# A change to a kernel

A Trainium2 kernel in raw Bass. Each change is traced through the code before it is run; then its result is given, and at the end why.

## The inputs

From the reference program:

~~~python
D_MODEL = 1024
BATCH = 1
SEQ = 256
DEPTH = 2
GRID_W = 64
CTX_LEN = 256
EPS = 1e-6
NEG_INF = -1e30
D_A = 1024
K_A = 3
N_HEADS = 8
N_KV = 2
HEAD_DIM = 128
GROUP = N_HEADS // N_KV
Q_W = N_HEADS * HEAD_DIM
KV_W = N_KV * HEAD_DIM
WINDOW = 128
BLOCK = 128
ROPE_THETA = 10000.0
D_C = 1024
K_C = 4
LRU_BLOCKS = 8
LRU_BS = D_C // LRU_BLOCKS
LRU_C = 8.0
D_D = 1024
K_D = 31
N_BRANCH = 4
D_FF = -(-8 * D_MODEL // (3 * 256)) * 256
SPLIT_SIZES = (D_A, D_A, D_A, Q_W, KV_W, KV_W, D_C, D_C, D_D, D_D, N_BRANCH * D_MODEL)
N_IN = 3 * D_A + Q_W + 2 * KV_W + 2 * D_C + 2 * D_D + N_BRANCH * D_MODEL
kernel_name = 'hybrid_parallel_dit_block'
_drawn_inputs = setup_inputs
def setup_inputs(seed: int = 0) -> dict:
    key = jax.random.key(seed)
    ks = iter(jax.random.split(key, 40))
    f32 = jnp.float32
    def nrm(shape, scale):
        return jax.random.normal(next(ks), shape, f32) * scale
    u = jax.random.uniform(next(ks), (DEPTH, 2, D_C), f32, 0.9, 0.999)
    s = u ** (1.0 / LRU_C)
    lam = jnp.log(s) - jnp.log1p(-s)
    return {
        'x': nrm((BATCH, SEQ, D_MODEL), 1.0),
        'c': nrm((BATCH, D_MODEL), 1.0),
        'ctx': nrm((BATCH, CTX_LEN, D_MODEL), 1.0),
        'c_ctx': nrm((D_MODEL,), 1.0),
        'w_mod': nrm((DEPTH, D_MODEL, 6 * D_MODEL), 0.5 * D_MODEL ** -0.5),
        'b_mod': nrm((DEPTH, 6 * D_MODEL), 0.02),
        'g_mix': 1.0 + nrm((DEPTH, D_MODEL), 0.02),
        'w_in': nrm((DEPTH, D_MODEL, N_IN), D_MODEL ** -0.5),
        'conv_a': nrm((DEPTH, K_A, D_A), K_A ** -0.5),
        'sink': nrm((DEPTH, N_HEADS), 0.5),
        'conv_c': nrm((DEPTH, K_C, D_C), K_C ** -0.5),
        'conv_c_b': nrm((DEPTH, D_C), 0.02),
        'lru_wa': nrm((DEPTH, 2, LRU_BLOCKS, LRU_BS, LRU_BS), LRU_BS ** -0.5),
        'lru_ba': nrm((DEPTH, 2, D_C), 0.02),
        'lru_wx': nrm((DEPTH, 2, LRU_BLOCKS, LRU_BS, LRU_BS), LRU_BS ** -0.5),
        'lru_bx': nrm((DEPTH, 2, D_C), 0.02),
        'lru_lam': lam,
        'conv_d': nrm((DEPTH, K_D, D_D), K_D ** -0.5),
        'conv_d_b': nrm((DEPTH, D_D), 0.02),
        'ln_d_g': 1.0 + nrm((DEPTH, D_D), 0.02),
        'ln_d_b': nrm((DEPTH, D_D), 0.02),
        'w_a_out': nrm((DEPTH, D_A, D_MODEL), D_A ** -0.5),
        'w_b_out': nrm((DEPTH, Q_W, D_MODEL), Q_W ** -0.5),
        'w_c_out': nrm((DEPTH, D_C, D_MODEL), D_C ** -0.5),
        'w_d_out': nrm((DEPTH, D_D, D_MODEL), D_D ** -0.5),
        'w_out': nrm((DEPTH, D_MODEL, D_MODEL), D_MODEL ** -0.5),
        'g_ffn': 1.0 + nrm((DEPTH, D_MODEL), 0.02),
        'w_ffn_in': nrm((DEPTH, D_MODEL, 2 * D_FF), D_MODEL ** -0.5),
        'w_ffn_out': nrm((DEPTH, D_FF, D_MODEL), D_FF ** -0.5),
        'g_final': 1.0 + nrm((D_MODEL,), 0.02),
    }
def setup_inputs(seed=0):
    import zlib
    import numpy as np
    out = dict(_drawn_inputs(seed))
    spreads = {}
    factors = {'g_mix': 3.714,
     'sink': 8.0,
     'lru_ba': 48.656,
     'lru_bx': 37.798,
     'conv_d_b': 38.489,
     'ln_d_g': 64.0,
     'ln_d_b': 64.0,
     'g_ffn': 7.502,
     'g_final': 8.419,
     'conv_c_b': 3.563}
    for name, (base, spread) in spreads.items():
        noise = np.random.default_rng([zlib.crc32(name.encode()), seed]).standard_normal(out[name].shape)
        drawn = base * np.exp(spread * noise) if base else spread * noise
        out[name] = jnp.asarray(drawn.astype(out[name].dtype))
    for name, factor in factors.items():
        out[name] = (out[name] * factor).astype(out[name].dtype)
    return out
~~~

## The kernel

This version passes the check below. Parts that the changes do not touch are left out, as marked.

~~~python
from contextlib import ExitStack
import numpy as np
import concourse.bass as bass
from concourse import mybir
P = 128
F32 = mybir.dt.float32
F32R = mybir.dt.float32r
ALU = mybir.AluOpType
ACT = mybir.ActivationFunctionType
AX = mybir.AxisListType
ds = bass.ds
DEPTH = 2
D = 1024
KC = D // P
NX = 256
NC = 256
NT = NX + NC
HEADS, KVH, HD = 8, 2, 128
# ... lines 19 to 28 left out
HALF = SLAB // 2
SHORT = FF_PARTS[-1] * P
LAST_OUT = f"ff_out{len(FF_PARTS) - 1}"
# ... lines 32 to 35 left out
UNIT_AT = {at: w for w, at in enumerate((name, i) for name, lo, hi in UNIT_RUN for i in range(lo, hi))}
# ... lines 37 to 68 left out
STAGES = [("c_in", 8), ("kv", 2), ("q", 4), ("d_in", 8), ("c_out", 8), ("b_out", 8), ("a_cu", 8), ("a_b", 4),
# ... lines 70 to 72 left out
LAYER_SLABS = sum(n for _, n in STAGES)
# ... lines 74 to 81 left out
def unit_column(w, c):
    at = 0
    for lo, hi in UNIT_BATCHES:
        both = [x for x in range(lo, hi) if unit_vectors(x) == 2]
        if lo <= w < hi:
            return at + 16 * (w - lo if c == 0 else hi - lo + w - lo)
        at += 16 * (hi - lo + len(both))
# ... lines 89 to 92 left out
def pair_base(layer, stage):
    n = layer * LAYER_SLABS
    for name, k in STAGES:
        if name == stage:
            return n // 2
# ... lines 98 to 104 stand in the diff
        self.names = names.split()
        self.base = base
    def at(self, n, name):
        return n * len(self.names) + (self.base + self.names.index(name) + 1)
def build(nc, stream, modw, lruw, xT, cT, prm, rope, consts, outT):
    with ExitStack() as ctx:
# ... lines 111 to 122 left out
        S, SR = sb_and_rounded("S", KC * NT)
        G = sb("G", KC * GW)
        CD = sb("CD", KC * NT)
# ... lines 126 to 129 left out
        TMP, TMPR = sb_and_rounded("TMP", 7 * NT)
# ... lines 131 to 145 left out
        PS = ctx.enter_context(nc.psum_tensor("PS", [P, 8, 512], F32))
# ... lines 147 to 153 left out
        KT = [tmp(0), tmp(1)]
        KH = [SR[:, t * NT:(t + 1) * NT] for t in range(2)]
        KL = [TMPR[:, t * NT:(t + 1) * NT] for t in range(2)]
# ... lines 157 to 163 left out
        QH = [SR[:, (2 + s) * NT:(3 + s) * NT] for s in range(2)]
        QL = [TMPR[:, (2 + s) * NT:(3 + s) * NT] for s in range(2)]
# ... lines 166 to 178 left out
        def row(t, j, w=NT, a=0):
            return t[:, j * NT + a:j * NT + a + w] if isinstance(j, int) else t[:, ds(j * NT + a, w)]
# ... lines 181 to 201 left out
        def bank(b, w=NT, a=0):
            return PS[:, b, a:a + w]
# ... lines 204 to 216 left out
        lo_done = [[sem(f"lo_done{h}_{s}") for s in range(2)] for h in range(2)]
# ... lines 218 to 231 left out
        def stage_sems(l):
            a = {}
            def st(name, names=""):
                a[name] = Steps(sem(f"{name}_{l}"), names)
            def both(name, names, turns):
                a[name] = Steps(sem(name), names) if l == 0 else Steps(L[0][name].sem, names, turns * len(names.split()))
# ... lines 238 to 252 left out
            both("cf_a", "ru sq th", KC)
            both("cf_v", "u0 u1 u2 u3 p", KC)
            both("ci_a", "r0 r1 i0 i1 t0 t1 a0 a1", KC)
            both("ci_s", "s0 s1", KC)
            both("ci_v", "iu0 iu1 w0 w1", KC)
            both("ci_r", "b0 b1 h0 h1 rec y", KC)
            st("ci_h", "zh")
            st("ci_l", "zl")
            st("ci_p", "gates")
            st("ac_a", "c" if l else "c zh")
            st("ac_v", "c0 c1 c2" if l else "c0 c1 c2 zl")
            st("cd")
            both("bz_h", "z", KC)
            both("bz_l", "z", KC)
            both("ab_a", "z0 z1", KC // 2)
            st("ab_v", "p0 l0 l1" if l else "e0 e1 p0 p1 l0")
            for nm in ("co", "ao", "do"):
                both(f"{nm}_a", "sg", KC)
            st("bo_a", "sg")
            both("ao_v", "t", KC)
            both("do_v", "t", KC)
            st("bo_v", "s")
            again("kv_a", "c0 sw v0 v1 x0 x1 h0 h1")
            again("kv_v", "a0 a1 b0 s0 b1 s1 vl l0 l1")
            st("q_a", "sw x0 x1" if l == 0 else "sw")
            st("q_v", "a0 b0 s0 b1 s1")
            ctx_unit = l == 0
# ... lines 280 to 286 stand in the diff
            tiles = range(KC)
            again("ln_v", " ".join([f"a{k}" for k in tiles[1:]] + ["mu"] + [f"c{k}" for k in tiles] + [f"v{k}" for k in tiles[1:]]
                                + ["rstd", "n0"]
# ... lines 290 to 292 left out
            st("ln_h")
            st("ln_l")
            st("pad_v")
            st("ws_a")
            st("ws_v")
            for nm in ("wo", "fo"):
                st(f"{nm}_v", "x0")
            for f in range(len(FF_PARTS)):
                both(f"fi{f}_a", "sg zh", FF_PARTS[f])
                both(f"fi{f}_v", "p z", FF_PARTS[f])
# ... lines 303 to 312 left out
            for s in range(2):
                e.wait_ge(tile_done[s], 2 * pair_base(l, stage))
        def out_of(e, l, stage, n):
# ... lines 316 to 321 stand in the diff
            return 2 if l == 0 else 1
        @block.sync
        def _(sp):
            def load(n, s, words=SLAB):
                sp.dma_start(RAW[:, s * SLAB:s * SLAB + words], slab_of(stream, n)[:, 0:words]).then_inc(raw_loaded[s], 16)
            def load_unit(w):
# ... lines 328 to 330 left out
                elif w == 1:
# ... lines 332 to 348 left out
            for l in range(DEPTH):
# ... lines 350 to 354 left out
                sp.dma_start(CD[:, :], lruw[l]).then_inc(lru_loaded, 16)
# ... lines 356 to 372 left out
                if l == 0:
                    units = {pair_base(0, name) + i - (w == 0): w for (name, i), w in UNIT_AT.items()}
# ... lines 375 to 381 left out
            for j in range(4):
                part = slice(j * KC // 4 * NX, (j + 1) * KC // 4 * NX)
                sp.wait_ge(fin_v, 1 + NX // P + (j + 1) * KC // 4)
                sp.dma_start(outT[:, part], CD[:, part]).then_inc(out_stored, 16)
            sp.wait_ge(out_stored, 64)
        @block.gpsimd
        def _(pool):
# ... lines 389 to 440 left out
        def _(pe):
# ... lines 442 to 449 left out
            def products(s, t, z, w, k, nk=KC):
                zh, zl, at = z
# ... lines 452 to 506 left out
            def stage(l, name, ops, nk=KC, before=None, pairs=None, ready=None):
                b = pair_base(l, name)
                first, end = pairs or (0, dict(STAGES)[name] // 2)
# ... lines 510 to 646 left out
            for l in range(DEPTH):
# ... lines 648 to 654 left out
                def gates(n):
# ... lines 656 to 658 left out
                    for g in range(4):
                        last = mm(bank(4 + g), CD[:, n * NT + g * P:n * NT + (g + 1) * P], tmp(n % 2), True, True)
# ... lines 661 to 667 left out
                b = pair_base(l, "kv")
# ... lines 669 to 680 left out
                        last.then_inc(tile_done[1], 1)
                units = 3 if l == 0 else 2
                dv, da, dp = a["di_v"], a["di_a"], a["di_p"]
# ... lines 684 to 689 stand in the diff
                        mm(bank(4 + u), QH[s][:, block], KL[kv], False, False)
                        last = mm(bank(4 + u), QL[s][:, block], KH[kv], False, True)
                    else:
                        for q in range(2):
                            block, out = slice(NX + q * P, NX + (q + 1) * P), bank(6, NC, q * NC)
                            mm(out, QH[s][:, block], KH[kv][:, NX:NT], True, False)
                            mm(out, QH[s][:, block], KL[kv][:, NX:NT], False, False)
                            last = mm(out, QL[s][:, block], KH[kv][:, NX:NT], False, True)
                    last.then_inc(a["di_s"].sem, 1)
                def turn(n, u):
# ... lines 700 to 702 left out
                    last.then_inc(dp.sem, 1)
                PTHS = TMPR[:, 5 * NT:7 * NT].rearrange("p (u k t) -> p u k t", u=2, k=4)
                PTLS = PADR[:, 0:2 * NT].rearrange("p (u k t) -> p u k t", u=2, k=4)
                def weigh(n, which, kv):
                    first = which == "o01"
                    pe.wait_ge(da.sem, da.at(n, "t1" if first else "t2"))
                    out = bank(7, 2 * P, 0 if first else NX).rearrange("p (u t) -> p u t", u=2)
                    def keys(t, r):
                        return t[:, :, r] if first else t[:, 0].rearrange("p (q r) t -> p q r t", q=2)[:, :, r]
                    chunks = [(r, r if first else 2 + r) for r in range(4 if first else 2)]
                    for r, c in chunks:
                        mm(out, values(4, kv, c), keys(PTHS, r), r == 0, False)
                        mm(out, values(6, kv, c), keys(PTHS, r), False, False)
                    pe.wait_ge(a["di_l"].sem, a["di_l"].at(n, "p1" if first else "p2"))
                    for r, c in chunks:
                        last = mm(out, values(4, kv, c), keys(PTLS, r), False, r == len(chunks) - 1)
                    last.then_inc(dp.sem, 1)
# ... lines 720 to 723 left out
                pe.wait_ge(a["kv_v"].sem, a["kv_v"].at(0, "l1"))
                pe.wait_ge(a["ci_r"].sem, a["ci_r"].at(KC - 1, "h1"))
                for u in range(2):
                    scores(0, u, 0, 0)
# ... lines 728 to 739 stand in the diff
                        for done in range(done, steps):
                            t, k = divmod(done, KC)
                            if done == KC // 2:
                                second_half(b + n // 2, s)
                            last = products(s, t, H, W, k)
# ... lines 745 to 756 stand in the diff
                for s in range(2):
                    slab(b, s, [(H, W), (Z, W)], order=(1, 0) if s and l == 0 else (0, 1), halves=1)
                stage(l, "b_out", [(H, W), (Z2 if l else Z, W)], before=lambda k: pe.wait_ge(a["bz_l"].sem, a["bz_l"].at(k, "z")))
# ... lines 760 to 800 left out
        def _(act):
            def fn(out, in_, f, **kw):
                return nc.scalar.activation(out, in_, f, **kw)
            def high(m, s, halves=range(2), half=HALF):
                act.wait_ge(raw_loaded[s], 16 * m + 16)
                for h in halves:
                    x = slice(s * SLAB + h * half, s * SLAB + (h + 1) * half)
                    fn(WH[:, x], RAW[:, x], ACT.Copy).then_inc(hi_done[s], 1)
# ... lines 809 to 816 left out
            def mod_copy(q, u):
                act.wait_ge(mod_used[1], u + 1)
                fn(MROW[q % 2], bank(5 + q % 2, NX), ACT.Copy).then_inc(mod_copied, 1)
# ... lines 820 to 850 left out
            def stage_and_squares(l, name, after, nm, w):
                b, end = pair_base(l, name), (l, name) == (DEPTH - 1, STAGES[-1][0])
# ... lines 853 to 874 left out
            def unscaled_high(l, rows, shifts=False):
                a, vectors = L[l], range(seqs_of(l))
                if shifts:
                    act.wait_ge(a["mod_v"].sem, a["mod_v"].at(0, "a2" if l else "a3"))
                    for c in vectors:
                        fn(ushift(HH, c), shift_of(c), ACT.Copy).then_inc(a["un_h"].sem, 1)
# ... lines 881 to 938 left out
            for l in range(DEPTH):
# ... lines 940 to 949 left out
                ks = a["kv_a"]
                b = pair_base(l, "c_in")
                fa, fv = a["cf_a"], a["cf_v"]
                def front(n):
                    s, m = n % 2, b + n // 2
                    act.wait_ge(tile_done[s], 2 * m + 1)
                    fn(padded(n, 2), seqs(bank(2 * s), 2), ACT.Copy).then_inc(fa.sem, 1)
# ... lines 957 to 981 left out
                def z_high(n):
                    act.wait_ge(a["ci_r"].sem, a["ci_r"].at(n, "y"))
                    fn(row(ZH, n, W), lru(n, 5, W), ACT.Copy).then_inc(a["ci_h"].sem, 1)
                for n in range(KC):
# ... lines 986 to 989 left out
                    high(m + 1, s)
# ... lines 991 to 995 left out
                def swapped(source, home):
                    for q in range(4):
                        to, at = slice(32 * q, 32 * q + 32), slice(32 * (q ^ 1), 32 * (q ^ 1) + 32)
                        last = fn(PS[to, home, 0:NT].rearrange("p (t n) -> p t n", t=2), source[at, :, 0:NX], ACT.Copy)
                    return last
                b = pair_base(l, "kv")
                tiles(b, 0)
                for t in range(2):
                    fn(KR[t], bank(t), ACT.Copy).then_inc(*((slab_out[0], 1) if t else (ks.sem, 1)))
                act.wait_ge(slab_out[1], b + 1)
                high(b + 1, 0)
# ... lines 1007 to 1009 left out
                act.wait_ge(ks.sem, ks.at(0, "c0"))
                out_of(act, l, "kv", 0)
                swapped(CD[:, 4 * NT:6 * NT].rearrange("p (t n) -> p t n", t=2), 6).then_inc(ks.sem, 1)
                act.wait_ge(a["ci_l"].sem, KC - 1)
                tiles(b, 1)
                for t in range(2):
                    fn(row(SR, 4 + t), bank(2 + t), ACT.Copy).then_inc(ks.sem, 1)
                high(b + 1, 1)
                roots(KC - 1)
# ... lines 1019 to 1024 stand in the diff
                    return body
                def q_in(n, s, m):
                    qs = a["q_a"].sem
                    if n == 0:
# ... lines 1029 to 1034 stand in the diff
                            fn(row(CD, 2 * n + t, NC, NX), bank(2 * s + t, NC, NX), ACT.Copy).then_inc(qs, 1)
                b = pair_base(l, "q")
                act.wait_ge(a["kv_v"].sem, a["kv_v"].at(0, "a1"))
# ... lines 1038 to 1057 stand in the diff
                    sm = 14 * u
                    act.wait_ge(dv.sem, dv.at(n, f"n{u}"))
                    if u < 2:
                        fn(seqs(bank(4 + u), 2) if l and n == 0 else PR[u], seqs(bank(4 + u), 2), ACT.Exp, scale=SCALE, bias=SM[:, sm + 4:sm + 5],
                           accum_out=SM[:, sm + 6:sm + 7]).then_inc(da.sem, 1)
                    else:
                        for q in range(2):
                            fn(PR[0][:, q], bank(6, NC, q * NC), ACT.Exp, scale=SCALE,
                               bias=SM[:, sm + 4 + q:sm + 5 + q], accum_out=SM[:, sm + 6 + q:sm + 7 + q]).then_inc(da.sem, 1)
                    act.wait_ge(dv.sem, dv.at(n, f"f{u}"))
                    q = 2 if u == 2 else 1
                    fn(SM[:, sm + 8:sm + 8 + q], SM[:, sm + 8:sm + 8 + q], ACT.Exp).then_inc(da.sem, 1)
                tiles(b + 1, 1)
                high(b + 2, 1)
                for u in range(2):
                    probs(0, u)
                if l == 0:
                    z_high(KC - 1)
# ... lines 1076 to 1081 stand in the diff
                        if u == 2:
                            act.wait_ge(dp.sem, dp.at(n, "o01"))
                        if (n, u) == (0, 1):
                            act.wait_ge(a["ci_l"].sem, KC)
                        fn(PTH[u % 2], bank(4 + u), ACT.Copy).then_inc(da.sem, 1)
                    for u in range(2):
                        if n > 0:
# ... lines 1089 to 1094 stand in the diff
                    turned(1)
                    if units == 3:
                        turned(2)
# ... lines 1098 to 1106 stand in the diff
                        high(m + 1, s)
                b = pair_base(l, "d_in")
# ... lines 1109 to 1118 stand in the diff
                        high(m + 1, s)
                        all_out(act, l, "c_out")
                        gate("co")(n, s, m)
                        fn(row(ZH, n, W, NX), row(CD, n, W), ACT.Copy).then_inc(a["bz_h"].sem, 1)
                else:
                    stage(l, "c_out", gate("co"), some=(0, 3))
                    b = pair_base(l, "c_out") + 3
                    tiles(b, 0)
# ... lines 1127 to 1133 stand in the diff
                    gate("co")(KC - 1, 1, b)
                    high(b + 1, 1)
                stage(l, "b_out", gate("bo"))
                def a_cu(n, s, m):
                    sa, sv = a["ac_a"], a["ac_v"]
                    fn(tmp(s, 0, W), bank(2 * s, W), ACT.Copy).then_inc(sa.sem, 1)
                    if l:
                        return
                    act.wait_ge(sv.sem, sv.at(n, "c2"))
                    fn(row(ZH, n, W), tmp(2 + s, 0, W), ACT.Copy).then_inc(sa.sem, 1)
                stage(l, "a_cu", a_cu)
                def a_b(n, s, m):
                    for t in range(2):
# ... lines 1147 to 1150 left out
                        fn(row(ZH, 2 * n + t, W), bank(6 + t, W) if l else tmp(2 * s + t, 0, W), ACT.Copy).then_inc(a["ab_a"].sem, 1)
# ... lines 1152 to 1154 left out
                for k in range(KC):
                    act.wait_ge(lv.sem, lv.at(0, f"c{k}"))
                    fn(padded(k, C), seqs(row(CD, k, W), C), ACT.Square).then_inc(la.sem, 1)
# ... lines 1158 to 1166 left out
                for k in range(KC):
                    act.wait_ge(lv.sem, max(lv.at(0, f"n{k}"), lv.at(0, f"s{k - 2}") if k > 1 else 0))
                    fn(bank(5 + k % 2, W), row(CD, k, W), ACT.Sigmoid, bias=par(l, "ln_b", k)).then_inc(la.sem, 1)
# ... lines 1170 to 1188 left out
                for k in range(KC):
                    act.wait_ge(lv.sem, lv.at(0, f"s{k}"))
                    fn(row(ZH, k, W), row(CD, k, W), ACT.Copy).then_inc(a["ln_h"].sem, 1)
# ... lines 1192 to 1196 left out
                for s in range(2):
                    if s:
                        act.wait_ge(tile_done[s], 2 * b + 1)
                        for k in range(KC - 1):
                            out_of(act, l, "d_out", k)
                            fn(row(ZH, k, W), row(S, k, W), ACT.Copy).then_inc(a["ws_a"].sem, 1)
# ... lines 1203 to 1210 left out
                fn(row(ZH, KC - 1, W), row(S, KC - 1, W), ACT.Copy).then_inc(a["ws_a"].sem, 1)
# ... lines 1212 to 1220 left out
                turns = (3, 5) if l else (5, 6)
# ... lines 1222 to 1224 left out
                fn(tmp(1, 0, W), bank(7, W), ACT.Copy).then_inc(a["un_h"].sem, 1)
                if l:
                    table(ACT.Sigmoid)
                for f in range(len(FF_PARTS)):
                    fa, fv = a[f"fi{f}_a"], a[f"fi{f}_v"]
                    def ff_in(n, s, m):
                        fn(tmp(s, 0, W), bank(2 * s, W), ACT.Sigmoid).then_inc(fa.sem, 1)
                        act.wait_ge(fv.sem, fv.at(n, "z"))
                        fn(row(HH, n, W), bank(7, W), ACT.Copy).then_inc(fa.sem, 1)
                    def unscaled_in(m):
# ... lines 1235 to 1241 left out
                        fn(row(HH, 0, W), bank(7, W), ACT.Copy).then_inc(fa.sem, 1)
# ... lines 1243 to 1253 left out
        def _(dve):
            V = nc.vector
            def tt(out, x, y, op):
                return V.tensor_tensor(out, x, y, op)
# ... lines 1258 to 1261 left out
            MUL, ADD, SUB, MAX = ALU.mult, ALU.add, ALU.subtract, ALU.max
            def stage(l, name, body, some=None, opening=None):
# ... lines 1264 to 1285 left out
                else:
                    turn = b + hi == pair_base(l, LAST_OUT)
# ... lines 1288 to 1354 left out
                dve.wait_ge(lv.sem, lv.at(0, "p0"))
# ... lines 1356 to 1376 left out
            for l in range(DEPTH):
# ... lines 1378 to 1398 left out
                if l == 0:
# ... lines 1400 to 1408 left out
                    for p in range(KC // 2):
                        dve.wait_ge(mod_cols, p + 1)
                        for c in range(2):
                            tt(MOD[:, c * 48:c * 48 + 16].rearrange("p (h n) -> p h n", h=2)[:, :, 2 * p:2 * p + 2],
                               PS[:, 4, 0:32].rearrange("p (h n c) -> p c h n", h=2, c=2)[:, c, :, 2 * p:2 * p + 2],
                               par(l, "b_mod", 0, 16).rearrange("p (h n) -> p h n", h=2)[:, :, 2 * p:2 * p + 2], ADD).then_inc(mv.sem, 1)
                        dve.wait_ge(mv.sem, mv.at(0, f"m1_{p}"))
                        for c in range(2):
                            stt(AMP[:, c * KC + 2 * p:c * KC + 2 * p + 2], MOD[:, c * 48 + 8 + 2 * p:c * 48 + 10 + 2 * p], 1.0,
                                par(l, "g_mix", 2 * p, 2), ADD, MUL).then_inc(mv.sem, 1)
# ... lines 1419 to 1422 left out
                        def first_low(k, c):
                            dve.wait_ge(na, KC + 1 + 2 * k + c + 1)
                            stt(row(HL, k, NX, c * NX), row(S, k, NX, c * NX), MOD[:, c * 48 + k:c * 48 + k + 1],
                                row(HH, k, NX, c * NX).bitcast(F32), ADD, SUB).then_inc(nh, 1)
# ... lines 1427 to 1442 left out
                def norm(nm, which, shift, c_all):
# ... lines 1444 to 1453 left out
                    def lows(k):
                        for c in [c for c in range(c_all) if not on_gpsimd(k, c, c_all)]:
                            dve.wait_ge(na, KC + 1 + k * c_all + c + 1)
                            stt(row(rest, k, NX, c * NX), scratch(nm, k, c, c_all),
                                MOD[:, c * 48 + shift + k:c * 48 + shift + k + 1],
                                row(rounded, k, NX, c * NX).bitcast(F32), ADD, SUB).then_inc(nh, 1)
# ... lines 1460 to 1481 left out
                def lows(n):
                    s, m = n % 2, b + n // 2
                    for h in range(2):
                        dve.wait_ge(hi_done[s], 2 * m + (h + 1))
                        x = slice(s * SLAB + h * HALF, s * SLAB + (h + 1) * HALF)
                        tt(WL[:, x], RAW[:, x], WH[:, x].bitcast(F32), SUB).then_inc(lo_done[h][s], 1)
                def front(n):
# ... lines 1489 to 1500 left out
                    stt(padded(n, C), seqs(tmp(4, 0, W), C), 1.0 / GELU_A, seqs(bank(2 * s + 1, W), C), ADD, MUL).then_inc(fv.sem, 1)
                def gelu(n):
                    s = n % 2
                    dve.wait_ge(fa.sem, fa.at(n, "th"))
                    stt(padded(n, C), seqs(tmp(4, 0, W), C), 1.0, seqs(bank(2 * s + 1, W), C), ADD, MUL).then_inc(slab_out[s], 1)
                def weights(n):
                    for d in range(2):
                        dve.wait_ge(aa.sem, aa.at(n, f"i{d}"))
                        u, i = tmp(n % 2), lru(n, 2 * d + 1)
                        stt(seqs(i, 2), seqs(i, 2), 1.0, seqs(u, 2) if d else ctx_first(u), ADD, MUL).then_inc(av.sem, 1)
                def sums(n):
                    for d in range(2):
# ... lines 1513 to 1515 left out
                        stt(x, lru(n, 6 + d), 1.0, x, ADD, MUL).then_inc(av.sem, 1)
                def driven(n, d):
                    return bank(4 + d) if n == KC - 1 else lru(n, 2 * d + 1)
                def drives(n):
                    for d in range(2):
                        dve.wait_ge(a["ci_s"].sem, a["ci_s"].at(n, f"s{d}"))
                        dve.wait_ge(av.sem, av.at(n, f"w{d}"))
                        tt(driven(n, d), lru(n, 2 * d + 1), lru(n, 2 * d), MUL).then_inc(ar.sem, 1)
                def scans(n):
                    for d in range(2):
# ... lines 1526 to 1529 left out
                        V.tensor_tensor_scan(h, c, x, 0.0, MUL, ADD).then_inc(ar.sem, 1)
                def outputs(n):
                    dve.wait_ge(ar.sem, ar.at(n, "h1"))
                    tt(seqs(lru(n, 0, W), C), ctx_first(lru(n, 4))[:, 0:C], seqs(lru(n, 5, W), C), ADD).then_inc(ar.sem, 1)
# ... lines 1534 to 1560 left out
                def gated(which, first=False, at=0):
                    def body(n, s, m):
                        sa = a[which + "_a"]
                        dve.wait_ge(sa.sem, sa.at(n, "sg"))
                        if first:
                            tt(row(S, n, W), tmp(at + s, 0, W), bank(2 * s + 1, W), MUL).then_inc(slab_out[s], 1)
                        else:
                            sv = a[which + "_v"]
                            dve.wait_ge(slab_out[1 - s], m + (1 + s))
                            tt(bank(7, W), tmp(s, 0, W), bank(2 * s + 1, W), MUL).then_inc(sv.sem, 1)
                            dve.wait_ge(sv.sem, sv.at(n, "t"))
                            tt(row(S, n, W), row(S, n, W), bank(7, W), ADD).then_inc(slab_out[s], 1)
                    return body
                def cosines(sa, sv, n, s, out):
# ... lines 1575 to 1587 stand in the diff
                dve.wait_ge(av.sem, av.at(KC - 1, "iu1"))
                for t in range(2):
                    if t == 0:
                        dve.wait_ge(a["kv_a"].sem, a["kv_a"].at(0, "c0"))
                    else:
                        out_of(dve, l, "kv", 0)
                    tt(KT[t][:, 0:NX], KR[t][:, 0:NX], COS, MUL).then_inc(kv.sem, 1)
                turned(kv, ks, 0, 6, lambda t: KT[t][:, 0:NX])
# ... lines 1596 to 1623 stand in the diff
                    q = 2 if u == 2 else 1
                    return (SM[:, 14 * u + 2 * j:14 * u + 2 * j + q] for j in range(7))
                def maxima(n, u):
                    sink = par(l, "sink", n)
# ... lines 1628 to 1630 left out
                    mx, mm_, nm, _, es, _, _ = scalars(u)
                    dve.wait_ge(a["di_s"].sem, a["di_s"].at(n, f"s{u}"))
                    if u < 2:
                        far = bank(4 + u, P, (1 - u) * P)
                        step(tt(far, far, TRI[u], ADD), f"k{u}")
# ... lines 1636 to 1640 left out
                    ts(es, mm_, -1.0, sink, MUL, ADD).then_inc(dv.sem, 1)
                def normalised(n, u):
# ... lines 1643 to 1645 left out
                    _, _, _, dn, es, d2, rd = scalars(u)
                    dve.wait_ge(da.sem, da.at(n, f"e{u}"))
                    step(tt(d2, dn, es, ADD), f"d{u}")
# ... lines 1649 to 1667 left out
                def turned_low(n, u):
                    dve.wait_ge(da.sem, da.at(n, f"t{u}"))
                    tt(PTL[u % 2], bank(4 + u), PTH[u % 2].bitcast(F32), SUB).then_inc(a["di_l"].sem, 1)
                def d_in_slab(n, s, m):
# ... lines 1672 to 1692 left out
                    dve.wait_ge(da.sem, da.at(n, "th"))
                    stt(padded(n, C), padded(n, C), 1.0, seqs(bank(2 * s, W), C), ADD, MUL).then_inc(slab_out[s], 1)
# ... lines 1695 to 1697 left out
                def conv_d(taps):
                    sv = a["cd"].sem
                    for i, k in taps:
                        for t in range(2):
# ... lines 1702 to 1705 left out
                            if k > 0:
                                dve.wait_ge(sv, 2 * conv_order().index((i, k - 1)) + t + 1)
# ... lines 1708 to 1711 left out
                            ins.then_inc(sv, 1)
                all_out(dve, l, "c_out")
                b = pair_base(l, "c_out")
                for n in range(KC):
                    s, m = n % 2, b + n // 2
                    conv_d(conv_taps("c_out", n))
                    if n == KC - 1 and l == 0:
                        for k in range(KC):
                            dve.wait_ge(a["bz_h"].sem, a["bz_h"].at(k, "z"))
                            z_low(k, W, row(CD, k, W)).then_inc(a["bz_l"].sem, 1)
                    dve.wait_ge(tile_done[s], 2 * m + 2)
                    gated("co", first=True)(n, s, m)
                    if l:
                        dve.wait_ge(a["bz_h"].sem, a["bz_h"].at(n, "z"))
                        z_low(n, W, row(CD, n, W), NX).then_inc(a["bz_l"].sem, 1)
# ... lines 1727 to 1729 left out
                for n in range(KC):
# ... lines 1731 to 1737 left out
                    tt(part, tmp(s, 0, W), bank(2 * s + 1, W), MUL).then_inc(slab_out[s], 1)
                    conv_d(taps[-1:])
                    dve.wait_ge(slab_out[s], m + 2)
                    tt(row(S, n, W), row(S, n, W), part, ADD).then_inc(a["bo_v"].sem, 1)
# ... lines 1742 to 1744 left out
                for n in range(KC):
                    s, m = n % 2, b + n // 2
                    sa, sv, taps = a["ac_a"], a["ac_v"], conv_taps("a_cu", n)
# ... lines 1748 to 1750 left out
                    dve.wait_ge(sa.sem, sa.at(n, "c"))
# ... lines 1752 to 1754 left out
                    for k in range(TAPS_A):
                        if k == 0:
                            dve.wait_ge(slab_out[s], m + 2)
                        else:
                            dve.wait_ge(sv.sem, sv.at(n, f"c{k - 1}"))
# ... lines 1760 to 1763 left out
                        (stt(o, src, w, acc, MUL, ADD) if k else ts(o, src, w, None, MUL)).then_inc(sv.sem, 1)
                        conv_d(taps[2 + k:3 + k])
                    conv_d(taps[2 + TAPS_A:])
                    if l == 0:
                        dve.wait_ge(sa.sem, sa.at(n, "zh"))
                        z_low(n, W, tmp(2 + s, 0, W)).then_inc(sv.sem, 1)
                all_out(dve, l, "a_b")
                b = pair_base(l, "a_b")
                for n in range(KC // 2):
                    s, m = n % 2, b + n // 2
                    sa, sv, taps = a["ab_a"], a["ab_v"], conv_taps("a_b", n)
                    conv_d(taps[:3])
                    dve.wait_ge(tile_done[s], 2 * m + 2)
                    if l:
                        dve.wait_ge(a["ac_v"].sem, a["ac_v"].at(2 * n + 1, "c2"))
                        if n > 0:
                            dve.wait_ge(sv.sem, sv.at(n - 1, "l1"))
                        for t in range(2):
                            tt(bank(6 + t, W), bank(2 * s + t, W), row(S, 2 * n + t, W, NX), MUL)\
                                .then_inc(*((slab_out[s], 1) if t else (sv.sem, 1)))
                    else:
                        dve.wait_ge(a["ac_v"].sem, a["ac_v"].at(2 * n + 1, "zl"))
                        for t in range(2):
                            tt(tmp(2 * s + t, 0, W), row(ZH, 2 * n + t, W).bitcast(F32), row(ZL, 2 * n + t, W).bitcast(F32), ADD)\
                                .then_inc(sv.sem, 1)
                        for t in range(2):
                            dve.wait_ge(sv.sem, sv.at(n, f"e{t}"))
                            tt(tmp(2 * s + t, 0, W), bank(2 * s + t, W), tmp(2 * s + t, 0, W), MUL).then_inc(sv.sem, 1)
                    conv_d(taps[3:5])
                    for t in range(2):
                        dve.wait_ge(sa.sem, sa.at(n, f"z{t}"))
                        z_low(2 * n + t, W, bank(6 + t, W) if l else tmp(2 * s + t, 0, W))\
                            .then_inc(*((slab_out[s], 1) if t and l == 0 else (sv.sem, 1)))
# ... lines 1797 to 1886 left out
                def added_and_summed(name, gt, after, nm):
# ... lines 1888 to 1890 left out
                    end = KC - 1 if nm == "n2" else KC - 3
# ... lines 1892 to 1946 left out
                        dve.wait_ge(fa.sem, fa.at(n, "zh"))
# ... lines 1948 to 1969 left out
                        dve.wait_ge(fa.sem, fa.at(0, "zh"))
# ... lines 1971 to 1998 left out
    at = dict(zip(("a_b", "a_c", "a_u", "q", "k", "v", "r_g", "r_u", "d_v", "d_g", "gl"),
                  np.cumsum([0, D, D, D, D, 256, 256, D, D, D, D])))
# ... lines 2001 to 2078 left out
~~~

## The check

Each version is built for the chip and then run in the instruction-level simulator with its race detector on. The run must end, and the outputs must be finite and agree with the reference within bounds. A version can fail by a data race, a semaphore race, a deadlock, NaN or inf, wrong values, a read of memory that it has not written, or a refusal by the build. The simulator fills memory that was never written with NaN and refuses most reads of bytes that still belong to an earlier tile.

## Change 1, to the kernel above

~~~diff
--- before.py
+++ after.py
@@ -98,7 +98,8 @@
         n += k
     raise KeyError(stage)
 ATTENTION = [[("t0", 8), ("t1", 10), ("o01", 13), ("t2", 13), ("o2", 16)],
-             [("t0", 11), ("t1", 13), ("o01", 16)]]
+             [("t0", 10), ("t1", 12), ("o01", 16)]]
+LATE = 3
 class Steps:
     def __init__(self, sem, names, base=0):
         self.sem = sem
@@ -280,7 +281,8 @@
             st("di_qs")
             both("di_ql", "q", KC)
             st("di_l", "p0 p1 p2" if ctx_unit else "p0 p1")
-            st("di_a", "p0 e0 p1 e1 t0 " + ("p2a p2 e2 " if ctx_unit else "") + "t1 " + ("t2 " if ctx_unit else "") + "zh th")
+            st("di_a", "p0 e0 p1 e1 t0 " + ("p2a p2 e2 " if ctx_unit else "") + "t1 " + ("t2 " if ctx_unit else "") + "th")
+            both("di_z", "z", KC)
             st("di_v", "k0 m0 s0 n0 f0 k1 m1 s1 n1 f1 d0 r0 q0 d1 r1 q1 " + ("m2 s2 n2 f2 d2 r2 q2a q2" if ctx_unit else ""))
             st("di_s", " ".join(f"s{u}" for u in range(2 + ctx_unit)))
             st("di_p", " ".join(x for x, _ in ATTENTION[l] if x[0] in "to"))
@@ -316,6 +318,8 @@
             e.wait_ge(slab_out[n % 2], pair_base(l, stage) + n // 2 + 2)
         def swap_home(l, n):
             return 6 if l and n == 3 else 6 + n % 2
+        def head_query(l, n):
+            return bank(swap_home(l, 0), NX) if l and n == 0 else row(CD, n, NX if l else NT)
         def residual_of(name):
             return "wo" if name == "w_out" else "fo"
         def seqs_of(l):
@@ -684,6 +688,8 @@
                 def scores(n, u, kv, s):
                     if u == 0:
                         pe.wait_ge(a["di_ql"].sem, a["di_ql"].at(n, "q"))
+                    if n > 0:
+                        pe.wait_ge(a["di_l"].sem, a["di_l"].at(n - 1, f"p{u}"))
                     if u < 2:
                         block = slice(u * P, (u + 1) * P)
                         mm(bank(4 + u), QH[s][:, block], KH[kv], True, False)
@@ -728,12 +734,15 @@
                 b = pair_base(l, "d_in")
                 for n in range(HEADS):
                     kv, s = n // (HEADS // KVH), n % 2
-                    parts = list(ATTENTION[l])
+                    turns, (late, end) = list(ATTENTION[l][:-1]), ATTENTION[l][-1]
                     if n == 0:
-                        parts = [("s2", 4)] + parts if units == 3 else parts
+                        if units == 3:
+                            turns = [("s2", 4)] + turns[:2] + [(x, end - 1) for x, _ in turns[2:]]
                     else:
+                        turns = [("late", LATE)] + turns
                         for u in range(units):
                             scores(n, u, kv, s)
+                    parts = turns + [(late, end)] * (n == HEADS - 1)
                     begin(b + n // 2, s, 1)
                     done = 0
                     for x, steps in parts + [("", 2 * KC)]:
@@ -745,12 +754,16 @@
                             if k == KC - 1:
                                 last.then_inc(tile_done[s], 1)
                         done = steps
-                        if x and x[0] == "s":
+                        if x == "s2":
                             pe.wait_ge(a["q_v"].sem, a["q_v"].at(2, "s1"))
                             scores(n, 2, kv, s)
+                        elif x == "late":
+                            if n == 1 and l:
+                                pe.wait_ge(a["q_v"].sem, a["q_v"].at(2, "s1"))
+                            weigh(n - 1, late, (n - 1) // (HEADS // KVH))
                         elif x:
                             if n == 0 and x == "o01":
-                                pe.wait_ge(a["q_v"].sem, a["q_v"].at(2 if l else 3, "s1"))
+                                pe.wait_ge(a["q_v"].sem, a["q_v"].at(3, "s1"))
                             turn(n, int(x[1])) if x[0] == "t" else weigh(n, x, kv)
                 stage(l, "c_out", [(H, W), (Z, W)], before=lambda k: pe.wait_ge(a["ci_l"].sem, k + 1), pairs=(0, 3))
                 b = pair_base(l, "c_out") + 3
@@ -1019,6 +1032,10 @@
                 act.wait_ge(av.sem, av.at(KC - 1, "iu1"))
                 for t in range(2):
                     fn(KT[t][:, NX:NT], KR[t][:, NX:NT], ACT.Copy).then_inc(ks.sem, 1)
+                act.wait_ge(a["kv_v"].sem, a["kv_v"].at(0, "s1"))
+                act.wait_ge(ks.sem, ks.at(0, "x1"))
+                for t in range(2):
+                    fn(KH[t], KT[t], ACT.Copy).then_inc(ks.sem, 1)
                 def gate(which, at=0):
                     def body(n, s, m):
                         fn(tmp(at + s, 0, W), bank(2 * s, W), ACT.Sigmoid).then_inc(a[which + "_a"].sem, 1)
@@ -1029,6 +1046,8 @@
                         act.wait_ge(a["kv_v"].sem, a["kv_v"].at(0, "s1"))
                     if n > 1:
                         act.wait_ge(a["q_v"].sem, a["q_v"].at(2 if n == 3 and l else n - 2, "s1"))
+                    if n == 2 and l:
+                        act.wait_ge(a["di_ql"].sem, a["di_ql"].at(0, "q"))
                     swapped(PS[:, 2 * s:2 * s + 2, :], swap_home(l, n)).then_inc(qs, 1)
                     if l == 0:
                         for t in range(2):
@@ -1038,20 +1057,16 @@
                 dv, da, dp = a["di_v"], a["di_a"], a["di_p"]
                 units = 3 if l == 0 else 2
                 def stage_q(n, s):
-                    fn(row(SR, 2 + s, W), row(CD, n, W), ACT.Copy).then_inc(a["di_qs"].sem, 1)
+                    fn(row(SR, 2 + s, W), head_query(l, n), ACT.Copy).then_inc(a["di_qs"].sem, 1)
                 for n in range(3):
                     tiles(b + n // 2, n % 2)
                     if l:
                         high(b + n // 2 + 1, n % 2, range(1))
                     q_in(n, n % 2, b + n // 2)
-                    high(b + n // 2 + 1, n % 2, range(l, 2))
-                    if n == 0:
-                        act.wait_ge(ks.sem, ks.at(0, "x1"))
-                        for t in range(2):
-                            fn(KH[t], KT[t], ACT.Copy).then_inc(ks.sem, 1)
                     if n == 1:
                         act.wait_ge(a["q_v"].sem, a["q_v"].at(0, "s0"))
                         stage_q(0, 0)
+                    high(b + n // 2 + 1, n % 2, range(l, 2))
                     if n == 2:
                         table(ACT.Exp)
                 def probs(n, u):
@@ -1076,6 +1091,10 @@
                 q_in(3, 1, b + 1)
                 if l > 0:
                     z_high(KC - 1)
+                def head_out(n):
+                    act.wait_ge(dp.sem, dp.at(n, "o2" if units == 3 else "o01"))
+                    act.wait_ge(a["di_qs"].sem, n + 1)
+                    fn(row(CD, n, W), bank(7, W), ACT.Copy).then_inc(a["di_z"].sem, 1)
                 def d_in(n, s, m, more=True):
                     def turned(u):
                         act.wait_ge(dp.sem, dp.at(n, f"t{u}"))
@@ -1089,6 +1108,8 @@
                             probs(n, u)
                     if more:
                         stage_q(n + 1, 1 - s)
+                    if n > 0:
+                        head_out(n - 1)
                     turned(0)
                     if units == 3:
                         probs(n, 2)
@@ -1098,9 +1119,6 @@
                     if l > 0:
                         tiles(m, s)
                         high(m + 1, s)
-                    act.wait_ge(dp.sem, dp.at(n, "o2" if units == 3 else "o01"))
-                    act.wait_ge(a["di_qs"].sem, n + 1)
-                    fn(row(CD, n, W), bank(7, W), ACT.Copy).then_inc(da.sem, 1)
                     tiles(m, s)
                     fn(padded(n, C), seqs(bank(2 * s + 1, W), C), ACT.Tanh, scale=0.5).then_inc(da.sem, 1)
                     if l == 0:
@@ -1109,10 +1127,11 @@
                 act.wait_ge(a["q_v"].sem, a["q_v"].at(2, "s1"))
                 for n in range(KC):
                     d_in(n, n % 2, b + n // 2, more=n < KC - 1)
+                head_out(KC - 1)
                 table(ACT.Sigmoid)
                 if l:
                     b = pair_base(l, "c_out")
-                    act.wait_ge(da.sem, da.at(KC - 1, "zh"))
+                    act.wait_ge(a["di_z"].sem, a["di_z"].at(KC - 1, "z"))
                     for n in range(KC):
                         s, m = n % 2, b + n // 2
                         tiles(m, s)
@@ -1127,7 +1146,7 @@
                     high(b + 1, 0)
                     gate("co")(KC - 2, 0, b)
                     act.wait_ge(tile_done[1], 2 * b + 1)
-                    act.wait_ge(da.sem, da.at(KC - 1, "zh"))
+                    act.wait_ge(a["di_z"].sem, a["di_z"].at(KC - 1, "z"))
                     for k in range(KC):
                         fn(row(ZH, k, W), row(CD, k, W), ACT.Copy).then_inc(a["bz_h"].sem, 1)
                     tiles(b, 1)
@@ -1575,13 +1594,13 @@
                     for t in range(2):
                         dve.wait_ge(sa.sem, sa.at(n, f"x{t}" if "x0" in sa.names else "sw"))
                         tt(out(t), bank(2 * s + t, NX), COS, MUL).then_inc(*((slab_out[s], 1) if t else (sv.sem, 1)))
-                def turned(sv, sa, n, home, out):
+                def turned(sv, sa, n, home, out, total=None):
                     dve.wait_ge(sa.sem, sa.at(n, "sw"))
                     for t in range(2):
                         turn = bank(home, NX, t * NX)
                         tt(turn, turn, SIN, MUL).then_inc(sv.sem, 1)
                         dve.wait_ge(sv.sem, sv.at(n, f"b{t}"))
-                        tt(out(t), out(t), turn, ADD).then_inc(sv.sem, 1)
+                        tt((total or out)(t), out(t), turn, ADD).then_inc(sv.sem, 1)
                 b = pair_base(l, "kv")
                 kv, ks = a["kv_v"], a["kv_a"]
                 dve.wait_ge(rope_loaded, 16)
@@ -1596,28 +1615,30 @@
                 for t in range(2):
                     dve.wait_ge(ks.sem, ks.at(0, f"v{t}"))
                     tt(row(SR, 6 + t), bank(2 + t), row(SR, 4 + t).bitcast(F32), SUB).then_inc(*((slab_out[1], 1) if t else (kv.sem, 1)))
+                for t in range(2):
+                    dve.wait_ge(ks.sem, ks.at(0, f"h{t}"))
+                    tt(KL[t], KT[t], KH[t].bitcast(F32), SUB).then_inc(kv.sem, 1)
                 def query(n, t):
                     return row(CD, 2 * n + t, NX)
                 def q_low(n):
                     s = n % 2
                     dve.wait_ge(a["di_qs"].sem, n + 1)
-                    tt(QL[s][:, 0:W], row(CD, n, W), QH[s][:, 0:W].bitcast(F32), SUB).then_inc(a["di_ql"].sem, 1)
+                    tt(QL[s][:, 0:W], head_query(l, n), QH[s][:, 0:W].bitcast(F32), SUB).then_inc(a["di_ql"].sem, 1)
                 b = pair_base(l, "c_in")
                 for n in range(3):
-                    if n == 2:
+                    if n == 2 and l == 0:
                         q_low(0)
                     dve.wait_ge(tile_done[n % 2], 2 * (pair_base(l, "q") + n // 2) + 2)
                     cosines(a["q_a"], a["q_v"], n, n % 2, lambda t: query(n, t))
-                    turned(a["q_v"], a["q_a"], n, swap_home(l, n), lambda t: query(n, t))
+                    turned(a["q_v"], a["q_a"], n, swap_home(l, n), lambda t: query(n, t),
+                           lambda t: head_query(l, n)[:, 0:NX] if t == 0 and n == 0 else query(n, t))
+                    if n == 1 and l:
+                        q_low(0)
                     if n == 0:
                         drives(KC - 1)
                     if n == l:
                         scans(KC - 1)
                         outputs(KC - 1)
-                    if n == 1:
-                        for t in range(2):
-                            dve.wait_ge(ks.sem, ks.at(0, f"h{t}"))
-                            tt(KL[t], KT[t], KH[t].bitcast(F32), SUB).then_inc(kv.sem, 1)
                 dv, da = a["di_v"], a["di_a"]
                 units = 3 if l == 0 else 2
                 def scalars(u):
~~~

### Trace

1. Hunks in order.
- `ATTENTION[1]` moves t0/t1 to 10/12; `LATE = 3` is new.
- `di_a` drops `zh`; a new semaphore `di_z` has one step a head.
- `head_query`: bank 6 columns 0:256 for layer 1 head 0, otherwise the CD row.
- PE: `scores` waits for `di_l` of head n-1; the last weighing of head n-1 moves to step 3 of slab n (bank 7, PTH, PTL).
- ACT: KH copies move before the q stage (SR rows 0, 1); q_in(2) in layer 1 waits for `di_ql`; `stage_q` reads `head_query` and precedes `high`; `head_out` replaces the `zh` copy.
- ACT: the readers of z wait for `di_z`.
- DVE: `turned` gains `total`; KL moves before q; layer 1's `q_low(0)` moves after turned(1).

2. Part lists. Layer 0, n=0: s2 4, t0 8, t1 10, o01 15, t2 15, then 16. n=1..6: late 3, t0 8, t1 10, o01 13, t2 13, then 16. n=7 adds o2 at 16. Layer 1: n=0 is t0 10, t1 12; n=3 is late 3, t0 10, t1 12; n=7 adds o01 at 16. The `dp` order per head stays t0 t1 o01 t2 o2, and t0 t1 o01, matching `di_p`. No step is counted twice or lost.

3. `di_z`. `both("di_z", "z", KC)` gives layer 0 values 1..8 and layer 1 a base of 8, so `at(KC - 1, "z")` is 8 and then 16. `head_out(n-1)` runs for n=1..7 and `head_out(KC - 1)` follows: eight increments a layer. `th` takes the last place in `di_a`, and the printed increments follow that order. No printed line still asks `di_a` for `zh`.

4. Do scores(n) overwrite banks 4, 5, 6 while transposes of head n-1 are being read? ACT reads `bank(4 + u)` into PTH, then `turned_low` waits for `t{u}`, reads the bank and increments `di_l`. `scores` waits for `di_l.at(n - 1, f"p{u}")`, so both readers are done.

5. PTH and PTL under the late weighing. In layer 0, o2 of head 0 reads slot 0 at step 3 of slab 1. ACT writes slot 0 for head 1 after `dp.at(1, "t0")`, issued on PE after that weighing; the Trainium skill states that matmuls complete in program order. DVE's PTL write waits for ACT's `t0`. Layer 1's slot 1 follows from t1 in the same way. Closed.

6. Bank 7. Late o2(0) completes, and `head_out(0)` waits for it and reads the bank. The next write is o01(1), waiting only for `da.at(1, "t1")`. ACT issues turned(1) after `head_out(0)`; the skill calls ScalarE's queue strict FIFO, but is a later completion enough for an earlier read? The printed kernel leans on exactly this in `cosines`: the t=0 read increments `sv`, the t=1 read `slab_out`, and the latter releases the bank pair. That supports the ordering used here. In layer 1, late o01(1) waits for t1(1), which follows `head_out(0)`. The first bank 7 users wait for `q_v`: (3, s1) in layer 0, (2, s1) in layer 1, where n=3 uses bank 6.

7. CD rows. `head_out(n)` overwrites row n after `di_qs >= n+1`, so `stage_q(n)` has read it. DVE's `q_low(n)` also read it, but scores(n) waited for `di_ql` and the awaited weighing follows scores on PE. The stage_q(n+1) write to QH[1-s] follows probs(n), hence scores(n-1), including scores(0, 2).

8. Can late weighing deadlock? For n=1 PE needs p2 of head 0, supplied by ACT turned(2) and DVE in d_in(0), both before their head 1 work. ACT then blocks in `head_out(0)` for three products and the weighing. `high(m+1, s)` of the earlier turn supplied slab n's weights; steps 0..2 precede `second_half` at 4. At n=7 PE finishes its products and tile increments before the final weighing; ACT passes Tanh and then waits. No cycle.

9. KH and KL. ACT waits for `kv_v` s1 and `ks` x1 before copying KT to KH; DVE waits for `h{t}` before KL overwrites KT in place (KT and KL share TMP rows 0, 1). Increments remain `vl l0 l1` and `x0 x1 h0 h1`. Were SR rows 0, 1 busy one q tile earlier? DVE already ran `scans(KC - 1)` after the old copy, so its operands did not live there. DVE reaches s1 before waiting for h0, so no cycle appears.

10. Layer 1 `head_query`. DVE's sum for t=0 has out bank 6 columns 0:256, inputs CD row 0 and the same bank 6 bytes: fp32, one PSUM input, exact in-place overlap at the same positions. ACT waits for `q_v.at(0, "s0")` and writes SR row 2; DVE's q_low(0) waits for `di_qs`. Swapped(2) next overwrites bank 6 after q_v(0, s1) and `di_ql.at(0, "q")`. Both readers are protected. DVE issues q_low after turned(1), which needs swapped(1), issued by ACT before stage_q(0). No cycle.

11. Does `stage_q(0)` share bank 6 with another engine? After s0, DVE still runs b1 and s1 on bank 6 columns 256:512, while ACT needs only s0. The bytes are disjoint, but the Trainium skill, on PSUM, says different columns of one bank and quadrant still collide if accessed simultaneously. No semaphore orders s1 before stage_q(0). After swapped(0), ACT runs half a slab of `high`, a tile wait, another half, and four copies of swapped(1) before stage_q. DVE has a0, a1, b0, s0, b1, s1, each 256 columns. At the skill's cycle costs DVE needs about 2.4 µs; the four 512-column copies alone cost ACT about 2.4 µs and both `high` halves add to that. Overlap is unlikely on this schedule, although only timing separates the pair.

12. Layer 0's stage_q reads ACT-written columns 256:512 of CD row 0. DVE `cosines` waits for x0 before the s0 that ACT awaits, so that write is ordered. Moving `high` behind this wait blocks nothing that s0 needs.

13. Tail of d_in. `th` of head 7 now precedes the final weighing, so DVE may enter `conv_d` of c_out earlier. ACT's gate follows `head_out(7)`, and DVE's first S write waits for a c_out tile that PE makes after weighing. Where `conv_d` writes is left out; no verdict rests on it.

14. Weighing: counts, reuse and progress close on printed semaphores. The riskiest new access is the bank 6 query: its bytes close at `act.wait_ge(a["di_ql"].sem, a["di_ql"].at(0, "q"))`, leaving the possible, timing-dependent bank conflict of step 11. The omitted conv lines add doubt. The forecast is a pass, with a PSUM bank conflict as the leading alternative.

Verdict before the run: it passes the check (chance of passing: 62 in 100).

### Result

The version failed with a data race.

~~~text
PsumBankConflict: PSUM bank conflict (core 0): Activation READ(PS) and the earlier DVE WRITE(PS) both use PSUM bank 6, partitions 0-31, and nothing orders them: the earlier instruction is DVE instruction #1668 and engine Activation is only synchronized with DVE instructions through #1667.
Prior Instruction I-17223 : DVE TensorTensor out=[dt.float32@PS_set+3328:[[4096, 128], [1, 256]]] in=[dt.float32@PS_set+3328:[[4096, 128], [1, 256]], dt.float32@ROPE_set+256:[[512, 128], [1, 256]]] op=AluOpType.mult  update:S[q_v_1]++1
Current Instruction I-12734 : ACT Activation wait:S[q_v_1]>=3 out=[dt.float32r@SR_49_set+1024:[[4096, 128], [1, 256]]] in=[dt.float32@PS_set+3072:[[4096, 128], [1, 256]], 0, 1, 0] func=ActivationFunctionType.Copy  update:S[di_qs_1]++1
~~~

## Trying a fix

Step 11 found it: ACT's `stage_q(0)` read at 3072 needs `q_v_1` >= 3, `s0`, while DVE #1668 is `b1`, writing 3328 in bank 6. A repair must wait for `s1`, DVE's last access before `q_low(0)`; layer 0 reads CD and keeps `s0`.

~~~diff
--- before.py
+++ after.py
@@ -1065,5 +1065,5 @@
                     q_in(n, n % 2, b + n // 2)
                     if n == 1:
-                        act.wait_ge(a["q_v"].sem, a["q_v"].at(0, "s0"))
+                        act.wait_ge(a["q_v"].sem, a["q_v"].at(0, "s1" if l else "s0"))
                         stage_q(0, 0)
                     high(b + n // 2 + 1, n % 2, range(l, 2))
~~~

The awaited count becomes 5, so `b1` and `s1` both finish before ACT reads bank 6. DVE next touches that bank in `q_low(0)`, behind `di_qs`. Both steps need only `swapped(0)`, issued earlier by ACT, so no cycle arises. Remaining doubts lie later in layer 1: `q_low(0)` now precedes `scans(KC - 1)`, whose homes are left out, and head 7's final weighing overlaps the start of `conv_d`. A pass is expected. Chance of passing: 75 in 100.

The patched version passed the check.

The run confirms that the wait for `s1` cures the reported conflict and that no later fault stops the check; the patched version was not run on a chip. In layer 1 this copy, and what ACT issues after it, can no longer run beside b1 and s1. "Both steps need only `swapped(0)`" is false: a printed `tile_done` wait precedes them too. That head 7's weighing "overlaps the start of `conv_d`" was a guess at left-out lines.

## Why change 1 failed

The deciding rule is in the message and on the Trainium skill's PSUM page: two engines may not use one bank and quadrant at once, even at disjoint columns, so a wait must order them.

Before the change the same `s0` wait was enough, because `stage_q` read `row(CD, n, W)` in SBUF.

A chip can be harmed too: the skill gives `PSUM_COLLISION`, and wrong data for colliding reads, when the accesses overlap. Whether this schedule makes them overlap on a chip is not run.

The trace in hindsight. Step 11 found the exact pair and then let it go: "Overlap is unlikely on this schedule, although only timing separates the pair." It had already written "No semaphore orders s1 before stage_q(0)" and cited the same-bank rule. The unchecked assumption was that an estimate near 2.4 µs could settle a missing order. The check runs with its race detector on, so the missing order decides, whatever the durations are.

Step 10 closed only the bytes of the query and the later overwrite by `swapped`. Step 14 then forecast a pass while ranking this conflict as merely possible, although the missing order was already certain from what step 11 wrote. A smaller slip is in step 9: "DVE already ran `scans(KC - 1)` after the old copy" holds only in layer 1, where `turned(1)` waits for a swap that ACT issued after that copy. In layer 0 no printed wait ordered the two.

To carry over. When a change moves an operand from SBUF into a PSUM bank, recheck every wait of its writers and readers against all other engines' accesses to that bank and quadrant, disjoint columns included. An estimate of durations does not stand in for a missing wait.
